# A change to a kernel

A Trainium2 kernel in Tile. Each change is traced through the code before it is run; then its result is given, and at the end why.

## The inputs

From the reference program:

~~~python
D_MODEL = 2048
BATCH = 1
SEQ = 128
DEPTH = 2
DEC_BATCH = 1
DEC_SEQ = 128
PAST_LEN = 128
GRID_W = 64
HEAD_DIM = 128
NA_HEADS = 4
GQA_Q_HEADS = 8
GQA_KV_HEADS = 2
GQA_GROUP = GQA_Q_HEADS // GQA_KV_HEADS
DIFF_HEADS = 4
DIFF_QK_DIM = HEAD_DIM // 2
NA_KH = 8
NA_KW = 16
NA_QC = NA_KW
NA_CB = 2 * NA_KW
Q_BLOCK = 128
D_FF = 4 * D_MODEL
ROPE_THETA = 10000.0
EPS = 1e-6
N_MOD = 6
NEG_BIG = -1e30
NA_W = NA_HEADS * HEAD_DIM
GQA_QW = GQA_Q_HEADS * HEAD_DIM
GQA_KVW = GQA_KV_HEADS * HEAD_DIM
DIFF_W = DIFF_HEADS * HEAD_DIM
D_IN = 3 * NA_W + GQA_QW + 2 * GQA_KVW + 3 * DIFF_W
D_MIX = NA_W + GQA_QW + DIFF_W
IN_SPLITS = (NA_W, 2 * NA_W, 3 * NA_W,
             3 * NA_W + GQA_QW,
             3 * NA_W + GQA_QW + GQA_KVW,
             3 * NA_W + GQA_QW + 2 * GQA_KVW,
             3 * NA_W + GQA_QW + 2 * GQA_KVW + DIFF_W,
             3 * NA_W + GQA_QW + 2 * GQA_KVW + 2 * DIFF_W)
kernel_name = "hybrid_diffusion_prefix_trunk_step"
~~~

The reference program's inputs, by name, type and shape:

~~~text
x_prompt: float32 [1, 128, 2048]
x_sample: float32 [1, 128, 2048]
c: float32 [1, 2048]
cache_na_k: float32 [1, 2, 128, 4, 128]
cache_na_v: float32 [1, 2, 128, 4, 128]
cache_gqa_k: float32 [1, 2, 128, 2, 128]
cache_gqa_v: float32 [1, 2, 128, 2, 128]
cache_diff_k: float32 [1, 2, 128, 4, 128]
cache_diff_v: float32 [1, 2, 128, 4, 128]
c_ctx: float32 [2048]
w_ada: float32 [2, 2048, 12288]
b_ada: float32 [2, 12288]
norm_g: float32 [2, 4, 2048]
w_in: float32 [2, 2048, 4608]
w_out: float32 [2, 2048, 2048]
na_rpb: float32 [2, 4, 15, 31]
gqa_q_g: float32 [2, 128]
gqa_k_g: float32 [2, 128]
diff_lam: float32 [2, 4, 64]
diff_g: float32 [2, 128]
w_up: float32 [2, 2048, 8192]
w_down: float32 [2, 8192, 2048]
~~~

## The kernel

This version passes the check below. Parts that the changes do not touch are left out, as marked.

~~~python
import math
from contextlib import ExitStack
import numpy as np
import concourse.bass as bass
import concourse.tile as tile
from concourse import mybir
from concourse._compat import with_exitstack
F32 = mybir.dt.float32
F32R = mybir.dt.float32r
AF = mybir.ActivationFunctionType
ALU = mybir.AluOpType
AX = mybir.AxisListType
PSUM = bass.MemoryType.PSUM
DRAM = bass.MemoryType.DRAM
L = 2
D = 2048
P = 128
# ... lines 18 to 33 stand in the diff
        for ab, pos in enumerate((t // 64, t % 64)):
            ang = (pos.astype(np.float32)[:, None] * inv[None, :]).astype(np.float32)
            cs, sn = np.cos(ang).astype(np.float32), np.sin(ang).astype(np.float32)
            o = 2 * half * ab
            c[:, co + o:co + o + half] = cs
            c[:, co + o + half:co + o + 2 * half] = cs
            c[:, so + o:so + o + half] = -sn
# ... lines 41 to 44 left out
    c[:, C_MK:C_MK + 64] = np.where((kc >= ws) & (kc < ws + 16), np.float32(0.0), np.float32(NEG))
    return c
@with_exitstack
def trunk(ctx: ExitStack, tc: tile.TileContext, I, O):
    nc = tc.nc
    pe, act, dve, pool = nc.tensor, nc.scalar, nc.vector, nc.gpsimd
    const = ctx.enter_context(tc.tile_pool(name="const", bufs=1))
    wp = ctx.enter_context(tc.tile_pool(name="wp", bufs=1))
    sp = ctx.enter_context(tc.tile_pool(name="sp", bufs=1))
    ps = ctx.enter_context(tc.tile_pool(name="ps", bufs=1, space=PSUM))
    dp = ctx.enter_context(tc.tile_pool(name="dp", bufs=1, space=DRAM))
# ... lines 56 to 65 stand in the diff
    hf = const.tile([P, 8], F32, name="hf")
    mods = [[const.tile([P, KT, 2], F32, name=f"mod{l}_{i}") for i in range(4)] for l in range(L)]
# ... lines 68 to 74 stand in the diff
        dve.tensor_scalar(out, ss, 1.0 / n, EPS, ALU.mult, ALU.add)
        pool.tensor_tensor(out, out, hf[:, 0:width], ALU.pow)
# ... lines 77 to 92 stand in the diff
    def ada_mm(l, sec, blk, kq, raw):
        if kq == 0:
            ada_live["ps"] = ps.tile([P, 512], F32, tag="ada", bufs=1, name="ada")
        pa = ada_live["ps"]
        for g in range(4):
            pe.matmul(pa[32 * g:32 * g + 32, :], sT[:, 4 * kq + g, :], raw[:, g * 512:(g + 1) * 512],
                      start=(kq == 0), stop=(kq == 3), tile_position=(0, 32 * g))
        if kq == 3:
            pt = sb([P, 512], "pt")
            act.activation(pt, pa, AF.Copy)
            fast.append(ada_post(l, sec, blk, pt))
    gcs = {}
    def ada_post(l, sec, blk, pt):
        if sec in (2, 5):
            w = 0 if sec == 2 else 1
# ... lines 108 to 124 stand in the diff
            for j in range(4):
                tr(m[:, j * P:(j + 1) * P], pt[:, j * P:(j + 1) * P])
            yield
            w = 0 if sec < 3 else 1
            is_sc = sec in (1, 4)
            dst = mods[l][2 * w + (0 if is_sc else 1)]
            red = st1[:, 0:8].rearrange("p (j v) -> p j v", v=2)
            dve.tensor_reduce(red, m.rearrange("p (j g c) -> p j c g", g=4, c=32)[:, :, 0:2, :], AX.X, ALU.add)
            k0 = 4 * blk
            for v in range(2):
                b = baT[:, l, 16 * sec + k0:16 * sec + k0 + 4]
                o = dst[:, k0:k0 + 4, v]
                if is_sc:
                    dve.scalar_tensor_tensor(o, red[:, :, v], 1.0, b, ALU.add, ALU.add)
                    dve.tensor_tensor(o, o, ngT[:, l, 2 * w, k0:k0 + 4], ALU.mult)
# ... lines 140 to 252 stand in the diff
            return tiles[k // 4][:, k % 4, p, s * P:(s + 1) * P]
        return f
    def rope(v, heads, d):
# ... lines 256 to 263 stand in the diff
        v5 = v.rearrange("p (h a i k) -> p h a i k", h=heads, a=2, i=2)
        u5 = u[:, 0:w].rearrange("p (h a i k) -> p h a i k", h=heads, a=2, i=2)
        sv = cs[:, so:so + d].rearrange("p (a i k) -> p a i k", a=2, i=2)
        for i in range(2):
            sbc = sv[:, :, i, :].unsqueeze(1).to_broadcast([P, heads, 2, hd])
            dve.tensor_tensor(u5[:, :, :, i, :], v5[:, :, :, 1 - i, :], sbc, ALU.mult)
        dve.tensor_tensor(v, t[:, 0:w], u[:, 0:w], ALU.add)
# ... lines 271 to 277 stand in the diff
        yield
        rstd(r[:, 0:2 * heads], r[:, 0:2 * heads], P, 2 * heads)
        yield
        for s in range(2):
            for h in range(heads):
                c = slice(h * P, (h + 1) * P)
                i = s * heads + h
                dve.scalar_tensor_tensor(v[:, s, c], v[:, s, c], r[:, i:i + 1], g, ALU.mult, ALU.mult)
    def transposed(dst, src, n, scale=None):
        m = psm()
        for j in range(n):
            tr(m[:, j * P:(j + 1) * P], src[:, j * P:(j + 1) * P])
        yield
        mv = m[:, 0:n * P].rearrange("p (j q) -> p j q", j=n)
# ... lines 292 to 298 stand in the diff
        hi = sub[:, :, 0, s * P:(s + 1) * P]
        act.activation(hi, mv, AF.Copy)
        dve.tensor_tensor(sub[:, :, 1, s * P:(s + 1) * P], mv, hi.bitcast(F32), ALU.subtract)
    def softmax_unit(s, qT, kT, vs, sub, bias):
        nch = 1 + s
        keys = P * nch
        wk = sb([P, 2, 4, 256], "big", 5)
        pr, pT = wk[:, 0], wk[:, 1].rearrange("p h k -> p (h k)").rearrange("p (c n) -> p c n", c=2)
        hb = 4 // nch
        nm, sm = st2(), st2()
# ... lines 309 to 316 left out
        for b in range(nch):
            mv = ms[b].rearrange("p (h k) -> p h k", k=keys)
            if bias and s == 1:
                dve.tensor_tensor(mv[:, :, 0:P], mv[:, :, 0:P], biasB[:, b * hb:(b + 1) * hb, :], ALU.add)
            dve.tensor_reduce(nm[:, b * hb:(b + 1) * hb], mv, AX.X, ALU.max, negate=True)
        yield
        for b in range(nch):
            for i in range(hb):
                h = b * hb + i
                act.activation(pr[:, h, 0:keys], ms[b][:, i * keys:(i + 1) * keys], AF.Exp, bias=nm[:, h:h + 1],
                               accum_out=sm[:, h:h + 1])
        yield
        dve.reciprocal(sm[:, 0:4], sm[:, 0:4])
        for h in range(4):
            dve.tensor_scalar(pr[:, h, 0:keys], pr[:, h, 0:keys], sm[:, h:h + 1], None, ALU.mult)
        yield
        ms = []
        for c in range(nch):
            m = psm()
            ms.append(m)
            for h in range(4):
                tr(m[:, h * P:(h + 1) * P], pr[:, h, c * P:(c + 1) * P])
        yield
        for c in range(nch):
            if c == 0:
                act.activation(pT[:, c], ms[c], AF.Copy)
# ... lines 343 to 346 left out
        if vs(0, None) is not None:
# ... lines 348 to 350 left out
            for h in range(4):
                for c in range(nch):
                    pe.matmul(m[:, h * P:(h + 1) * P], vs(c, h), pT[:, c, h * P:(h + 1) * P],
                              start=(c == 0), stop=(c == nch - 1))
        yield
        split_out(sub, s, m)
    def gqa(l, stq, stk, oT):
# ... lines 358 to 366 stand in the diff
        yield from transposed(kT[:, 0:2, :], stk[:, 0, 0, 0:256], 2)
        yield from transposed(kT[:, 4:8:2, :], stk[:, 1, 0, 0:256], 2)
        yield from transposed(kT[:, 5:9:2, :], ck[:, 0:256], 2)
        for n in range(2):
            yield from head_norm(stq[:, :, n, :], 4, qg)
            rope(stq[:, 1, n, :], 4, 128)
            yield
            qT = [sb([P, 4, P], "qT", 2) for _ in range(2)]
            for s in range(2):
                yield from transposed(qT[s], stq[:, s, n, :], 4, P ** -0.5)
            for s in range(2):
# ... lines 378 to 380 left out
                        return kT[:, n, :]
                    return kT[:, 4 + 2 * n:6 + 2 * n, :].rearrange("p c k -> p (c k)")
                def vf(c, h):
                    if c == 0:
                        return stk[:, s, 0, 256 + n * P:256 + (n + 1) * P]
                    return cv[:, n * P:(n + 1) * P]
                yield from softmax_unit(s, qT[s], kf, vf, oT[1 + n], False)
# ... lines 388 to 395 stand in the diff
        yield from transposed(kT[:, 0:4, :], st01[:, 0, 1, :], 4)
        yield from transposed(kv[:, :, 0, :], st01[:, 1, 1, :], 4)
        yield from transposed(kv[:, :, 1, :], ck, 4)
        qT = [sb([P, 4, P], "qT", 2) for _ in range(2)]
        for s in range(2):
            yield from transposed(qT[s], st01[:, s, 0, :], 4, P ** -0.5)
        for s in range(2):
# ... lines 403 to 407 left out
            def vf(c, h):
                if h is None:
                    return None
                if c == 0:
                    return st2_[:, s, 0, h * P:(h + 1) * P]
                return cv[:, h * P:(h + 1) * P]
            yield from softmax_unit(s, qT[s], kf, vf, oT[0], True)
    def diff(l, stq, stkv, oT):
# ... lines 416 to 423 stand in the diff
        kT = sb([P, 12, P], "kT")
        kv = kT[:, 4:12, :].rearrange("p (h c) k -> p h c k", c=2)
        yield from transposed(kT[:, 0:4, :], stkv[:, 0, 0, :], 4)
        yield from transposed(kv[:, :, 0, :], stkv[:, 1, 0, :], 4)
        yield from transposed(kv[:, :, 1, :], ck, 4)
        qT = [sb([P, 4, P], "qT", 2) for _ in range(2)]
        for s in range(2):
            yield from transposed(qT[s], stq[:, s, 1, :], 4, 64 ** -0.5)
        for s in range(2):
# ... lines 433 to 436 left out
            wk = sb([P, 2, 4, 256], "big", 5)
            pr = [wk[:, 0], wk[:, 1]]
            for b in range(nch):
                ms = [psm() for _ in range(2)]
                for i in range(hb):
                    h = b * hb + i
                    for mp in range(2):
                        r = slice(64 * mp, 64 * mp + 64)
# ... lines 445 to 448 left out
                nm, sm = st2(), st2()
                for mp in range(2):
                    mv = ms[mp].rearrange("p (h k) -> p h k", k=keys)
                    dve.tensor_reduce(nm[:, 4 * mp:4 * mp + hb], mv, AX.X, ALU.max, negate=True)
                yield
                for mp in range(2):
                    for i in range(hb):
                        act.activation(pr[mp][:, b * hb + i, 0:keys], ms[mp][:, i * keys:(i + 1) * keys], AF.Exp,
                                       bias=nm[:, 4 * mp + i:4 * mp + i + 1],
                                       accum_out=sm[:, 4 * mp + i:4 * mp + i + 1])
# ... lines 459 to 461 left out
                dve.tensor_scalar(sm[:, 4:4 + hb], sm[:, 4:4 + hb], lam, None, ALU.mult)
                for i in range(hb):
                    h = b * hb + i
                    dve.tensor_scalar(pr[1][:, h, 0:keys], pr[1][:, h, 0:keys], sm[:, 4 + i:5 + i], None, ALU.mult)
                    dve.scalar_tensor_tensor(pr[0][:, h, 0:keys], pr[0][:, h, 0:keys], sm[:, i:i + 1],
                                             pr[1][:, h, 0:keys], ALU.mult, ALU.subtract)
# ... lines 468 to 470 left out
            for c in range(nch):
                m = psm()
                ms.append(m)
                for h in range(4):
                    tr(m[:, h * P:(h + 1) * P], pr[0][:, h, c * P:(c + 1) * P])
            yield
            for c in range(nch):
                if c == 0:
                    act.activation(pT[:, c], ms[c], AF.Copy)
                else:
                    dve.tensor_copy(pT[:, c], ms[c])
            yield
            m = psm()
            for h in range(4):
                hc = slice(h * P, (h + 1) * P)
                for c in range(nch):
                    v = stkv[:, s, 1, hc] if c == 0 else cv[:, hc]
# ... lines 488 to 499 stand in the diff
            yield
            m = psm()
            for h in range(4):
                tr(m[:, h * P:(h + 1) * P], o[:, h * P:(h + 1) * P])
            yield
            split_out(oT[3], s, m)
# ... lines 506 to 515 stand in the diff
        r = st2()
        dve.tensor_reduce(r[:, 0:2], pv, AX.X, ALU.add)
# ... lines 518 to 532 stand in the diff
    fast, slow = [], []
    def step_list(lst, n):
        for _ in range(n):
            if not lst:
                return
            try:
                next(lst[0])
# ... lines 540 to 545 left out
    def call(fn):
        items.append(("call", fn))
    def ada_items(l, secblks):
        return [("ada", I["w_ada"][l, sec * 4 + blk, kq], (l, sec, blk, kq)) for sec, blk in secblks for kq in range(4)]
    def modblocks(w):
        return [(3 * w + i, f) for f in range(4) for i in range(2)]
    def gateblocks(w):
        return [(3 * w + 2, b) for b in range(4)]
    def weave(trunk_items, fill, tail=0):
        nf = len(fill) - tail
        nt = sum(1 for i in trunk_items if i[0] == "t")
        t = used = 0
        for it in trunk_items:
            items.append(it)
            if it[0] == "t":
                t += 1
                while used < nf and used * nt < t * nf:
                    items.append(fill[used])
                    used += 1
        items.extend(fill[used:])
    def tchunks(src, base, n, grp, kts_of, pre=None):
        out = []
        for c in range(n):
            kts = kts_of(c)
# ... lines 570 to 584 stand in the diff
            S["oT"] = [sb([P, 4, 2, 256], "big", 5, F32R) for _ in range(4)]
        def start_gqa(S=S, l=l):
            S["g_gqa"] = gqa(l, S["34"], S["56"], S["oT"])
            slow.append(S["g_gqa"])
        def start_diff(S=S, l=l):
            S["g_diff"] = diff(l, S["56"], S["78"], S["oT"])
            slow.append(S["g_diff"])
        def start_na(S=S, l=l):
            S["g_na"] = na(l, S["01"], S["2"], S["oT"])
            slow.append(S["g_na"])
        xl = lhs_of(XT)
        k2 = lambda c: [2 * c, 2 * c + 1]
# ... lines 597 to 641 stand in the diff
            rest += tchunks(I["w_out"][l], 8 * nh, 8, Group(2, KT, o_lhs(), wout_done(nh)), ko, need)
        weave(rest, fill, 3)
        def after_attn(S=S, l=l):
            drain_fast()
            new_xt()
            residual(S["rows"], ssA[0], False)
# ... lines 648 to 668 stand in the diff
                c = slice(nt * 512, (nt + 1) * 512)
                rw = M["rows"][s]
                if q == 0:
# ... lines 672 to 679 stand in the diff
            return f
        rest = []
# ... lines 682 to 694 stand in the diff
        call(after_mlp)
    def drain_fast():
        while fast:
            step_list(fast, 1)
    chunks = [it for it in items if it[0] != "call"]
    raws = {}
    state = {"dma": 0, "live": 0, "split": 0}
    subs = [(i, j) for i, it in enumerate(chunks) if it[0] == "t" for j in range(2)]
    sub_no = {}
    for k, v in enumerate(subs):
        sub_no[v] = k
    splits = {}
    def issue():
        while state["dma"] < len(chunks) and state["live"] < NRAW:
            i = state["dma"]
            r = wp.tile([P, 2048], F32, tag="raw", bufs=NRAW, name="raw")
# ... lines 711 to 714 left out
    def split_to(k):
        while state["split"] <= min(k, len(subs) - 1):
# ... lines 717 to 720 left out
            wh = wp.tile([P, 1024], F32R, tag="wh", bufs=NW, name="wh")
            wl = wp.tile([P, 1024], F32R, tag="wl", bufs=NW, name="wl")
            act.activation(wh, r, AF.Copy)
            dve.tensor_tensor(wl, r, wh.bitcast(F32), ALU.subtract)
            splits[(i, j)] = (wh, wl)
# ... lines 726 to 731 left out
    for it in items:
        if it[0] == "call":
            it[1]()
            continue
        issue()
        if it[0] == "ada":
            l, sec, blk, kq = it[2]
            r = raws.pop(ci)
            ada_mm(l, sec, blk, kq, r)
            state["live"] -= 1
            issue()
            step_list(fast, 1)
# ... lines 744 to 753 stand in the diff
    drain_fast()
def _f(a):
    return np.ascontiguousarray(a)
def _layout(v):
    g = {}
    g["consts"] = _consts()
    g["xp"] = _f(v["x_prompt"].reshape(P, D))
    g["xs"] = _f(v["x_sample"].reshape(P, D))
    g["cT"] = _f(np.stack([v["c_ctx"].reshape(KT, P).T, v["c"].reshape(KT, P).T], 1))
    ba, ng = v["b_ada"], v["norm_g"]
    g["baT"] = _f(ba.reshape(L, 96, P).transpose(2, 0, 1))
    g["ngT"] = _f(ng.reshape(L, 4, KT, P).transpose(3, 0, 1, 2))
# ... lines 766 to 772 stand in the diff
    g["qg"], g["kg"], g["dg"] = _f(v["gqa_q_g"]), _f(v["gqa_k_g"]), _f(v["diff_g"])
    g["lam"] = _f(v["diff_lam"].reshape(L, 256))
    g["rpb"] = _f(v["na_rpb"][:, :, 6:9, :].reshape(L, 12, 31))
    for a, b in (("c_na_k", "cache_na_k"), ("c_na_v", "cache_na_v"), ("c_gqa_k", "cache_gqa_k"),
                 ("c_gqa_v", "cache_gqa_v"), ("c_diff_k", "cache_diff_k"), ("c_diff_v", "cache_diff_v")):
        g[a] = _f(v[b].reshape(L, P, -1))
    def tiles(w, kt):
        l, k, n = w.shape
        return w.reshape(l, k // (P * kt), kt, P, n).transpose(0, 1, 3, 2, 4).reshape(l, k // (P * kt), P, kt * n)
    wa = v["w_ada"].reshape(L, 4, 4, P, 24, 512).transpose(0, 4, 1, 3, 2, 5)
    g["w_ada"] = _f(wa.reshape(L, 24, 4, P, 2048))
    wi = v["w_in"]
    g["w_in"] = _f(np.concatenate(
        [tiles(wi[:, :, o:o + 1024], 2) for o in (1536, 2560, 3584, 0)] + [tiles(wi[:, :, 1024:1536], 4)], 1))
    wo = np.concatenate([v["w_out"][:, 512:], v["w_out"][:, :512]], 1)
    g["w_out"] = _f(np.concatenate([tiles(wo[:, :, o:o + 1024], 2) for o in (0, 1024)], 1))
    g["w_up"] = _f(np.concatenate([tiles(v["w_up"][:, :, o:o + 512], 4) for o in range(0, 8192, 512)], 1))
    g["w_down"] = _f(np.concatenate(
        [tiles(v["w_down"][:, k:k + 2048, o:o + 1024], 2) for k in range(0, 8192, 2048) for o in (0, 1024)], 1))
    return g
# ... lines 793 to 800 stand in the diff
    nc = bacc.Bacc("TRN2", target_bir_lowering=False, num_devices=1)
    arrays = {k + "_in": a for k, a in _layout({k: np.asarray(a) for k, a in inputs.items()}).items()}
    I = {k[:-3]: nc.dram_tensor(k, a.shape, mybir.dt.from_np(a.dtype), kind="ExternalInput").ap()
         for k, a in arrays.items()}
    O = {k: nc.dram_tensor(k + "_out", s, F32, kind="ExternalOutput").ap() for k, s in _OUTS.items()}
    with tile.TileContext(nc) as tc:
        build(tc, I, O)
    r = run_bass_kernel_spmd(nc, [arrays], core_ids=[0]).results[0]
    o = {k: r[k + "_out"] for k in _OUTS}
    kv = [o[k].reshape(1, L, P, -1, 128) for k in ("nk", "nv", "gk", "gv", "dk", "dv")]
    return (o["yp"].reshape(1, P, D), o["ys"].reshape(1, P, D)) + tuple(kv)
~~~

## The check

Each version is built for the chip and then run in the instruction-level simulator with its race detector on. The run must end, and the outputs must be finite and agree with the reference within bounds. A version can fail by a data race, a semaphore race, a deadlock, NaN or inf, wrong values, a read of memory that it has not written, or a refusal by the build. The simulator fills memory that was never written with NaN and refuses most reads of bytes that still belong to an earlier tile. Tile gives a tile its slot at its first write; tiles of one tag take their slots in the order in which the code first writes them, while other ready work may be reordered; a deadlock over slots is found when the kernel is built.

## Change 1, to the kernel above

~~~diff
--- before.py
+++ after.py
@@ -18,16 +18,22 @@
 KT = D // P
 EPS = 1e-6
 NEG = -1e30
-NRAW = 3
+NRAW = 5
 NW = 3
-C_ID, C_SEL, C_SV, C_GC, C_GS, C_DC, C_DS, C_MK, C_END = 0, 128, 160, 416, 544, 672, 736, 800, 864
+NTMP = 3
+NB = 4
+NACC = 4
+N3, N2 = 8, 16
+C_ID, C_SEL, C_GC, C_GS, C_DC, C_DS, C_MK, C_LO, C_SV, C_END = 0, 128, 160, 288, 416, 480, 544, 608, 609, 865
 def _consts():
     c = np.zeros((P, C_END), np.float32)
     c[:, C_ID:C_ID + P] = np.eye(P, dtype=np.float32)
     for g in range(4):
         for v in range(2):
-            c[32 * g + v, C_SEL + v] = 1.0
-            c[32 * g + v, C_SV + P * v:C_SV + P * (v + 1)] = 1.0
+            c[32 * g + v, C_SEL + v] = c[32 * g + v, C_SEL + 2 + v] = 1.0
+            for r in (v, 2 + v):
+                c[32 * g + r, C_SV + P * v:C_SV + P * (v + 1)] = 1.0
+            c[32 * g + 2 + v, C_LO] = -1.0
     t = np.arange(P)
     for half, co, so in ((32, C_GC, C_GS), (16, C_DC, C_DS)):
         inv = (np.float32(10000.0) ** (-np.arange(half, dtype=np.float32) / np.float32(half))).astype(np.float32)
@@ -56,10 +62,12 @@
     def sb(shape, tag, bufs=1, dt=F32):
         return sp.tile(shape, dt, tag=tag, bufs=bufs, name=tag)
     def psm():
-        return ps.tile([P, 512], F32, tag="m", bufs=2, name="m")
-    cs = const.tile([P, C_END], F32, name="cs")
+        return ps.tile([P, 512], F32, tag="m", bufs=7 - NACC, name="m")
+    cs = const.tile([P, C_SV], F32, name="cs")
     ident = cs[:, C_ID:C_ID + P]
-    x = [const.tile([P, D], F32, name=f"x{s}") for s in range(2)]
+    sv = const.tile([P, 2 * P], F32R, name="sv")
+    x = [None, None]
+    xd = [I["xp"], I["xs"]]
     sT = const.tile([P, KT, 32], F32, name="sT")
     baT = const.tile([P, L, 96], F32, name="baT")
     ngT = const.tile([P, L, 4, KT], F32, name="ngT")
@@ -68,7 +76,6 @@
     biasB = const.tile([P, 4, P], F32, name="biasB")
     bcs = const.tile([P, 3, P], F32, name="bcs")
     lam = const.tile([P, 1], F32, name="lam")
-    rz = const.tile([12, 127], F32, name="rz")
     ssA = [const.tile([P, 2, 4], F32, name=f"ssA{i}") for i in range(2)]
     st1 = const.tile([P, 8], F32, name="st1")
     def rstd(out, ss, n, width):
@@ -77,16 +84,16 @@
     def tr(out, in_):
         pe.transpose(out, in_, ident)
     def startup():
-        nc.scalar.dma_start(cs, I["consts"])
         cT = sb([P, 2, KT], "cT")
         nc.scalar.dma_start(cT, I["cT"])
+        nc.scalar.dma_start(cs, I["consts"][:, 0:C_SV])
+        svf = sb([P, 512], "tmp", NTMP)
+        nc.scalar.dma_start(svf[:, 0:2 * P], I["consts"][:, C_SV:C_END])
         nc.scalar.dma_start(baT, I["baT"])
         nc.scalar.dma_start(ngT, I["ngT"])
-        for s in range(2):
-            nc.scalar.dma_start(x[s], I["xp" if s == 0 else "xs"])
+        act.activation(sv, svf[:, 0:2 * P], AF.Copy)
         dve.memset(sT, 0.0)
         dve.memset(hf, -0.5)
-        dve.memset(rz, 0.0)
         for v in range(2):
             act.activation(sT[:, :, v], cT[:, v, :], AF.Silu)
     ada_live = {}
@@ -108,17 +115,20 @@
             if blk == 0:
                 gb = sb([P, 512], "gb")
                 gg = sb([P, 512], "gg")
-                pool.dma_start(gb, I["gb"][l, w])
-                pool.dma_start(gg, I["gg"][l, w])
-                gcs[(l, w)] = (sb([P, 512], "gc"), gb, gg)
+                nc.sync.dma_start(gb, I["gb"][l, w])
+                nc.sync.dma_start(gg, I["gg"][l, w])
+                gcs[(l, w)] = (sb([P, 512], "gc", dt=F32R), gb, gg)
             gc, gb, gg = gcs[(l, w)]
             yield
             m = psm()
             r = slice(32 * blk, 32 * blk + 32)
             pe.matmul(m[r, :], cs[:, C_SEL:C_SEL + 32], pt, start=True, stop=True, tile_position=(0, 32 * blk))
             yield
-            dve.tensor_tensor(gc[r, :], m[r, :], gb[r, :], ALU.add)
-            dve.tensor_tensor(gc[r, :], gc[r, :], gg[r, :], ALU.mult)
+            t, h = sb([P, 512], "tmp", NTMP), sb([P, 512], "tmp", NTMP, F32R)
+            dve.tensor_tensor(t[r, :], m[r, :], gb[r, :], ALU.add)
+            dve.tensor_tensor(t[r, :], t[r, :], gg[r, :], ALU.mult)
+            act.activation(h[r, :], t[r, :], AF.Copy)
+            dve.scalar_tensor_tensor(gc[r, :], h[r, :].bitcast(F32), cs[r, C_LO:C_LO + 1], t[r, :], ALU.mult, ALU.add)
         else:
             yield
             m = psm()
@@ -140,113 +150,143 @@
                 else:
                     dve.tensor_tensor(o, red[:, :, v], b, ALU.add)
     XT = [None] * 4
-    xn = [None, None]
+    xr = [None, None]
+    nt = [None]
     def new_xt():
         for f in range(4):
             XT[f] = sb([P, 4, 2, 256], f"XT{f}", dt=F32R)
     def make_xt(l, w, f):
         scl, sh = mods[l][2 * w], mods[l][2 * w + 1]
-        for s in range(2):
+        c = slice(512 * f, 512 * f + 512)
+        for s in range(2):
+            r = xr[s][:, s:s + 1]
+            xn, t = nt[0][:, 2 * s], nt[0][:, 2 * s + 1]
+            if s == 0:
+                dve.tensor_scalar(xn, x[s][:, c], r, None, ALU.mult)
+            else:
+                act.activation(xn, x[s][:, c], AF.Copy, scale=r)
             m = psm()
             for j in range(4):
                 k = 4 * f + j
-                tr(m[:, j * P:(j + 1) * P], xn[s][:, k * P:(k + 1) * P])
-            t = sb([P, 512], "tmp", 2)
+                tr(m[:, j * P:(j + 1) * P], xn[:, j * P:(j + 1) * P])
+            step = 2 if f == 0 else 4
             for j in range(4):
                 k = 4 * f + j
-                dve.tensor_scalar(t[:, j * P:(j + 1) * P], m[:, j * P:(j + 1) * P],
-                                  scl[:, k, s:s + 1], sh[:, k, s:s + 1], ALU.mult, ALU.add)
-            tv = t.rearrange("p (j q) -> p j q", j=4)
-            hi = XT[f][:, :, 0, s * P:(s + 1) * P]
-            act.activation(hi, tv, AF.Copy)
-            dve.tensor_tensor(XT[f][:, :, 1, s * P:(s + 1) * P], tv, hi.bitcast(F32), ALU.subtract)
+                jc = slice(j * P, (j + 1) * P)
+                if s == 0:
+                    dve.tensor_scalar(t[:, jc], m[:, jc], scl[:, k, s:s + 1], sh[:, k, s:s + 1], ALU.mult, ALU.add)
+                else:
+                    act.activation(t[:, jc], m[:, jc], AF.Identity, bias=sh[:, k, s:s + 1], scale=scl[:, k, s:s + 1])
+                if (j + 1) % step == 0:
+                    j0 = j + 1 - step
+                    tv = t[:, j0 * P:(j + 1) * P].rearrange("p (j q) -> p j q", j=step)
+                    hi = XT[f][:, j0:j + 1, 0, s * P:(s + 1) * P]
+                    act.activation(hi, tv, AF.Copy)
+                    dve.tensor_tensor(XT[f][:, j0:j + 1, 1, s * P:(s + 1) * P], tv, hi.bitcast(F32), ALU.subtract)
     def pre_norm_first():
-        r = st2()
-        for s in range(2):
-            xn[s] = sb([P, D], "stg", 4)
-            act.activation(xn[s], x[s], AF.Square, accum_out=r[:, s:s + 1])
-        rstd(r[:, 0:2], r[:, 0:2], D, 2)
-        for s in range(2):
+        nt[0] = sb([P, 4, 512], "big", 5)
+        for s in range(2):
+            x[s] = sb([P, D], "big", 5)
+            nc.sync.dma_start(x[s], xd[s])
+        for s in range(2):
+            r = st2()
+            ss2 = st2()
             for n in range(4):
-                c = slice(n * 512, (n + 1) * 512)
-                dve.tensor_scalar(xn[s][:, c], x[s][:, c], r[:, s:s + 1], None, ALU.mult)
+                j = sb([P, 512], "tmp", NTMP)
+                act.activation(j, x[s][:, 512 * n:512 * n + 512], AF.Square, accum_out=ss2[:, n:n + 1])
+            dve.tensor_reduce(r[:, s:s + 1], ss2[:, 0:4], AX.X, ALU.add)
+            rstd(r[:, s:s + 1], r[:, s:s + 1], D, 1)
+            xr[s] = r
     def st2():
-        return sb([P, 8], "st2", 4)
+        return sb([P, 8], "st2", 8)
     def gate_bc(l, w, s, n):
         m = psm()
         gc = gcs[(l, w)][0]
         r = slice(32 * n, 32 * n + 32)
-        pe.matmul(m, cs[r, C_SV + P * s:C_SV + P * (s + 1)], gc[r, :], start=True, stop=True,
+        pe.matmul(m, sv[r, P * s:P * (s + 1)], gc[r, :], start=True, stop=True,
                   tile_position=(32 * n, 0))
         return m
+    def store_x():
+        for s in range(2):
+            xd[s] = dp.tile([P, D], F32, tag="xd", bufs=4, name="xd")
+            nc.sync.dma_start(xd[s], x[s])
+    def load_x():
+        for s in range(2):
+            x[s] = sb([P, D], "stg", 4)
+            nc.sync.dma_start(x[s], xd[s])
     def residual(rows, ss, last):
-        r = st2()
-        dve.tensor_reduce(r[:, 0:2], ss, AX.X, ALU.add)
-        rstd(r[:, 0:2], r[:, 0:2], D, 2)
-        ss2 = st2()
-        for n in range(4):
-            for s in range(2):
+        if not last:
+            nt[0] = sb([P, 4, 512], "big", 5)
+        for s in range(2):
+            r = st2()
+            dve.tensor_reduce(r[:, 0:1], ss[:, s, :], AX.X, ALU.add)
+            rstd(r[:, 0:1], r[:, 0:1], D, 1)
+            ss2 = st2()
+            for n in range(4):
                 c = slice(n * 512, (n + 1) * 512)
-                dve.scalar_tensor_tensor(x[s][:, c], rows[s][:, c], r[:, s:s + 1], x[s][:, c], ALU.mult, ALU.add)
+                dve.scalar_tensor_tensor(x[s][:, c], rows[s][:, c], r[:, 0:1], x[s][:, c], ALU.mult, ALU.add)
                 if last:
                     nc.sync.dma_start(O["yp" if s == 0 else "ys"][:, c], x[s][:, c])
                 else:
-                    act.activation(rows[s][:, c], x[s][:, c], AF.Square, accum_out=ss2[:, 4 * s + n:4 * s + n + 1])
-        if last:
-            return
-        r2 = st2()
-        dve.tensor_reduce(r2[:, 0:2], ss2.rearrange("p (s n) -> p s n", s=2), AX.X, ALU.add)
-        rstd(r2[:, 0:2], r2[:, 0:2], D, 2)
-        for n in range(4):
-            for s in range(2):
-                c = slice(n * 512, (n + 1) * 512)
-                dve.tensor_scalar(rows[s][:, c], x[s][:, c], r2[:, s:s + 1], None, ALU.mult)
-        xn[0], xn[1] = rows
+                    act.activation(rows[s][:, c], x[s][:, c], AF.Square, accum_out=ss2[:, n:n + 1])
+            if not last:
+                xr[s] = st2()
+                dve.tensor_reduce(xr[s][:, s:s + 1], ss2[:, 0:4], AX.X, ALU.add)
+                rstd(xr[s][:, s:s + 1], xr[s][:, s:s + 1], D, 1)
     class Group:
-        def __init__(self, ntile, nk, lhs, done):
+        def __init__(self, ntile, nk, lhs, done, seg=None):
             self.n, self.nk, self.lhs, self.done = ntile, nk, lhs, done
+            self.seg = nk if seg is None else seg
             self.acc = None
             self.cnt = 0
-        def sub(self, kts, wh, wl):
-            cols = 512 * self.n
+        def run(self, steps):
             if self.acc is None:
-                self.acc = [[ps.tile([P, 512], F32, tag="acc", bufs=5, name="acc") for _ in range(self.n)]
+                self.acc = [[ps.tile([P, 512], F32, tag="acc", bufs=NACC, name="acc") for _ in range(self.n)]
                             for _ in range(2)]
-            for j, kt in enumerate(kts):
-                first, last = self.cnt == 0, self.cnt == self.nk - 1
-                for s in range(2):
-                    xh, xl = self.lhs(kt, s, 0), self.lhs(kt, s, 1)
-                    for n in range(self.n):
-                        c = slice(j * cols + n * 512, j * cols + (n + 1) * 512)
-                        a = self.acc[s][n]
+            q, i0 = divmod(self.cnt, self.seg)
+            end = i0 + len(steps) == self.seg
+            for s in range(2):
+                for n in range(self.n):
+                    a = self.acc[s][n]
+                    for i, (kt, wh, wl) in enumerate(steps):
+                        first, last = i0 + i == 0, i0 + i == self.seg - 1
+                        c = slice(n * 512, (n + 1) * 512)
+                        xh, xl = self.lhs(kt, s, 0), self.lhs(kt, s, 1)
                         pe.matmul(a, xh, wh[:, c], start=first, stop=False)
                         pe.matmul(a, xh, wl[:, c], start=False, stop=False)
                         pe.matmul(a, xl, wh[:, c], start=False, stop=last)
-                        if last:
-                            self.done(s, n, a)
-                self.cnt += 1
+                    if end:
+                        self.done(s, n, a, q)
+            self.cnt += len(steps)
+            if end:
+                self.acc = None
+        def left(self):
+            return self.seg - self.cnt % self.seg
     class UpGroup:
         def __init__(self, done):
             self.done = done
             self.acc = None
             self.cnt = 0
-        def sub(self, kts, wh, wl):
+        n = 1
+        def run(self, steps):
             if self.acc is None:
-                self.acc = [ps.tile([P, 512], F32, tag="acc", bufs=5, name="acc") for _ in range(4)]
-            for j, kt in enumerate(kts):
-                first, last = self.cnt == 0, self.cnt == KT - 1
-                xf = XT[kt // 4][:, kt % 4].rearrange("p h t -> p (h t)")
-                for f in range(4):
-                    c = slice(j * 512 + f * P, j * 512 + (f + 1) * P)
-                    a = self.acc[f]
-                    if first:
-                        pe.matmul(a, wh[:, c], xf, start=True, stop=False)
-                    pe.matmul(a[:, 0:256], wl[:, c], xf[:, 0:256], start=False, stop=False)
-                    if not first:
-                        pe.matmul(a, wh[:, c], xf, start=False, stop=last)
-                    if last:
-                        self.done(f, a)
-                self.cnt += 1
+                self.acc = [ps.tile([P, 512], F32, tag="acc", bufs=NACC, name="acc") for _ in range(2)]
+            end = self.cnt + len(steps) == KT
+            for f in range(4):
+                a = self.acc[f // 2][:, f % 2 * 256:f % 2 * 256 + 256]
+                c = slice(f * P, (f + 1) * P)
+                for i, (kt, wh, wl) in enumerate(steps):
+                    first = f % 2 == 0 and self.cnt + i == 0
+                    last = f % 2 == 1 and self.cnt + i == KT - 1
+                    xh, xl = XT[kt // 4][:, kt % 4, 0, :], XT[kt // 4][:, kt % 4, 1, :]
+                    pe.matmul(a, wh[:, c], xh, start=first, stop=False)
+                    pe.matmul(a, wh[:, c], xl, start=False, stop=False)
+                    pe.matmul(a, wl[:, c], xh, start=False, stop=last)
+                if end and f % 2:
+                    self.done(f // 2, self.acc[f // 2])
+            self.cnt += len(steps)
+        def left(self):
+            return KT - self.cnt
     def lhs_of(tiles, base=0):
         def f(kt, s, p):
             k = kt - base
@@ -256,8 +296,8 @@
         hd = d // 4
         co, so = (C_GC, C_GS) if d == 128 else (C_DC, C_DS)
         w = heads * d
-        t = sb([P, 512], "tmp", 2)
-        u = sb([P, 512], "tmp", 2)
+        t = sb([P, 512], "tmp", NTMP)
+        u = sb([P, 512], "tmp", NTMP)
         cb = cs[:, co:co + d].unsqueeze(1).to_broadcast([P, heads, d])
         dve.tensor_tensor(t[:, 0:w].rearrange("p (h d) -> p h d", h=heads), v.rearrange("p (h d) -> p h d", h=heads),
                           cb, ALU.mult)
@@ -271,7 +311,7 @@
     def head_norm(v, heads, g):
         r = st2()
         for s in range(2):
-            j = sb([P, 512], "tmp", 2)
+            j = sb([P, 512], "tmp", NTMP)
             act.activation(j[:, 0:heads * P], v[:, s, :], AF.Square)
             dve.tensor_reduce(r[:, s * heads:(s + 1) * heads], j[:, 0:heads * P].rearrange("p (h d) -> p h d", h=heads),
                               AX.X, ALU.add)
@@ -292,7 +332,7 @@
         act.activation(dst, mv, AF.Copy, scale=1.0 if scale is None else scale)
     def load_cache(nm, l, w):
         t = sb([P, 512], "ck" if nm.endswith("k") else "cv")
-        pool.dma_start(t[:, 0:w], I[nm][l])
+        nc.sync.dma_start(t[:, 0:w], I[nm][l])
         return t
     def split_out(sub, s, m):
         mv = m.rearrange("p (j q) -> p j q", j=4)
@@ -358,9 +398,9 @@
         qg, kg = bcs[:, 0, :], bcs[:, 1, :]
         ck = load_cache("c_gqa_k", l, 256)
         cv = load_cache("c_gqa_v", l, 256)
-        pool.dma_start(O["gv"][l], stk[:, 0, 0, 256:512])
+        nc.sync.dma_start(O["gv"][l], stk[:, 0, 0, 256:512])
         yield from head_norm(stk[:, :, 0, 0:256], 2, kg)
-        pool.dma_start(O["gk"][l], stk[:, 0, 0, 0:256])
+        nc.sync.dma_start(O["gk"][l], stk[:, 0, 0, 0:256])
         rope(stk[:, 1, 0, 0:256], 2, 128)
         yield
         kT = sb([P, 12, P], "kT")
@@ -388,8 +428,8 @@
     def na(l, st01, st2_, oT):
         ck = load_cache("c_na_k", l, 512)
         cv = load_cache("c_na_v", l, 512)
-        pool.dma_start(O["nk"][l], st01[:, 0, 1, :])
-        pool.dma_start(O["nv"][l], st2_[:, 0, 0, :])
+        nc.sync.dma_start(O["nk"][l], st01[:, 0, 1, :])
+        nc.sync.dma_start(O["nv"][l], st2_[:, 0, 0, :])
         kT = sb([P, 12, P], "kT")
         kv = kT[:, 4:12, :].rearrange("p (h c) k -> p h c k", c=2)
         yield
@@ -416,8 +456,8 @@
         ck = load_cache("c_diff_k", l, 512)
         cv = load_cache("c_diff_v", l, 512)
         dg = bcs[:, 2, :]
-        pool.dma_start(O["dk"][l], stkv[:, 0, 0, :])
-        pool.dma_start(O["dv"][l], stkv[:, 0, 1, :])
+        nc.sync.dma_start(O["dk"][l], stkv[:, 0, 0, :])
+        nc.sync.dma_start(O["dv"][l], stkv[:, 0, 1, :])
         rope(stkv[:, 1, 0, :], 8, 64)
         yield
         rope(stq[:, 1, 1, :], 8, 64)
@@ -488,12 +528,12 @@
                     pe.matmul(m[:, hc], pT[:, c, hc], v, start=(c == 0), stop=(c == nch - 1))
             yield
             r = st2()
-            o = sb([P, 512], "tmp", 2)
+            o = sb([P, 512], "tmp", NTMP)
             act.activation(o, m, AF.Square)
             dve.tensor_reduce(r[:, 0:4], o.rearrange("p (h d) -> p h d", h=4), AX.X, ALU.add)
             rstd(r[:, 0:4], r[:, 0:4], P, 4)
             yield
-            o = sb([P, 512], "tmp", 2)
+            o = sb([P, 512], "tmp", NTMP)
             for h in range(4):
                 hc = slice(h * P, (h + 1) * P)
                 dve.scalar_tensor_tensor(o[:, hc], m[:, hc], r[:, h:h + 1], dg, ALU.mult, ALU.mult)
@@ -506,10 +546,11 @@
     def layer_consts(l):
         li = 0.8 - 0.6 * math.exp(-0.3 * l)
         for i, nm in enumerate(("qg", "kg", "dg")):
-            pool.dma_start(bcs[:, i, :], I[nm][l:l + 1, :].to_broadcast([P, P]))
+            nc.sync.dma_start(bcs[:, i, :], I[nm][l:l + 1, :].to_broadcast([P, P]))
         dve.tensor_scalar(bcs[:, 2, :], bcs[:, 2, :], 1.0 - li, None, ALU.mult)
-        lf = sb([P, 512], "tmp", 2)
-        pool.dma_start(lf[:, 0:256], I["lam"][l:l + 1, :].to_broadcast([P, 256]))
+        tg = ("big", 5) if l == 0 else ("stg", 4)
+        lf = sb([P, 512], *tg)
+        nc.sync.dma_start(lf[:, 0:256], I["lam"][l:l + 1, :].to_broadcast([P, 256]))
         lv = lf[:, 0:256].rearrange("p (a b d) -> p a b d", a=2, b=2)
         pv = lf[:, 256:384].rearrange("p (a d) -> p a d", a=2)
         dve.tensor_tensor(pv, lv[:, :, 0, :], lv[:, :, 1, :], ALU.mult)
@@ -518,15 +559,17 @@
         act.activation(r[:, 0:2], r[:, 0:2], AF.Exp)
         dve.tensor_tensor(lam, r[:, 0:1], r[:, 1:2], ALU.subtract)
         dve.tensor_scalar(lam, lam, li, None, ALU.add)
-        pool.dma_start(rz[:, 48:79], I["rpb"][l])
+        rz = lf[0:12, 384:511]
+        dve.memset(rz, 0.0)
+        nc.sync.dma_start(rz[:, 48:79], I["rpb"][l])
         sc = dp.tile([12, 64, 127], F32, tag="rpbz", bufs=1, name="rpbz")
-        pool.dma_start(sc, rz.unsqueeze(1).to_broadcast([12, 64, 127]))
+        nc.sync.dma_start(sc, rz.unsqueeze(1).to_broadcast([12, 64, 127]))
         for rq in range(2):
             for rk in range(2):
                 row = rk - rq + 1
                 b0 = sc[row:row + 1, 0, 63:127]
                 src = bass.AP(tensor=b0.tensor, offset=b0.offset, ap=[[126, 64], [3 * 64 * 127, 4], [1, 64]])
-                pool.dma_start(biasB[rq * 64:(rq + 1) * 64, :, rk * 64:(rk + 1) * 64], src)
+                nc.sync.dma_start(biasB[rq * 64:(rq + 1) * 64, :, rk * 64:(rk + 1) * 64], src)
         bv = biasB.rearrange("p h (r c) -> p (h r) c", r=2)
         dve.tensor_tensor(bv, bv, cs[:, C_MK:C_MK + 64].unsqueeze(1).to_broadcast([P, 8, 64]), ALU.add)
     items = []
@@ -570,15 +613,18 @@
             h = len(kts) // 2
             out.append(("t", src[base + c], grp, (kts[:h], kts[h:]), pre if pre is None else pre(kts)))
         return out
-    fill_next = []
     for l in range(L):
         S = {}
-        def stg_done(key, ntile, after=None, S=S):
-            def f(s, n, a):
+        def stg_done(key, ntile, after=None, S=S, nseg=4 if l == 0 else 1):
+            def f(s, n, a, q):
                 if key not in S:
                     S[key] = sb([P, 2, ntile, 512], "stg", 4)
-                act.activation(S[key][:, s, n, :], a, AF.Copy)
-                if s == 1 and n == ntile - 1 and after is not None:
+                o = S[key][:, s, n, :]
+                if q == 0:
+                    act.activation(o, a, AF.Copy)
+                else:
+                    dve.tensor_tensor(o, o, a, ALU.add)
+                if s == 1 and n == ntile - 1 and q == nseg - 1 and after is not None:
                     after()
             return f
         def begin(S=S):
@@ -597,45 +643,55 @@
         k4 = lambda c: [4 * c + i for i in range(4)]
         wi = I["w_in"][l]
         call(new_xt)
-        call(lambda l=l: layer_consts(l))
         call(begin)
-        gA = Group(2, KT, xl, stg_done("34", 2))
-        cA = tchunks(wi, 0, 8, gA, k2)
+        after = {"34": None, "56": start_gqa, "78": start_diff, "01": None}
+        gr = [Group(2, KT, xl, stg_done(key, 2, after[key]), 4 if l == 0 else None) for key in after]
+        cG = [tchunks(wi, 8 * i, 8, g, k2) for i, g in enumerate(gr)]
+        g2 = Group(1, KT, xl, stg_done("2", 1, start_na, nseg=1))
+        c2 = tchunks(wi, 32, 4, g2, k4)
+        fill = ada_items(l, gateblocks(0) + modblocks(1) if l == 0 else modblocks(1) + gateblocks(0))
         if l == 0:
             items.insert(0, ("call", startup))
+            a0 = ada_items(l, [(0, 0), (1, 0)])
+            items.extend(a0[:3])
             call(pre_norm_first)
+            items.extend(a0[3:])
             for f in range(4):
-                items.extend(ada_items(l, [(0, f), (1, f)]))
                 call(lambda f=f: (drain_fast(), make_xt(0, 0, f)))
-                items.extend(cA[2 * f:2 * f + 2])
-            rest = []
-            fill = ada_items(l, gateblocks(0) + modblocks(1))
+                ch = [c for cg in cG for c in cg[2 * f:2 * f + 2]]
+                if f == 1:
+                    call(lambda l=l: layer_consts(l))
+                if f < 3:
+                    weave(ch, ada_items(l, [(0, f + 1), (1, f + 1)]))
+                else:
+                    weave(ch, fill[:N3])
+            weave(c2, fill[N3:N2])
+            rest, fill = [], fill[N2:]
         else:
             for f in range(4):
                 call(lambda f=f: make_xt(1, 0, f))
-                items.extend(fill_next[f * len(fill_next) // 4:(f + 1) * len(fill_next) // 4])
-            rest = list(cA)
-            fill = ada_items(l, gateblocks(0) + modblocks(1))
-        rest += tchunks(wi, 8, 8, Group(2, KT, xl, stg_done("56", 2, start_gqa)), k2)
-        rest += tchunks(wi, 16, 8, Group(2, KT, xl, stg_done("78", 2, start_diff)), k2)
-        rest += tchunks(wi, 24, 8, Group(2, KT, xl, stg_done("01", 2)), k2)
-        rest += tchunks(wi, 32, 4, Group(1, KT, xl, stg_done("2", 1, start_na)), k4)
+            items.extend(fill[:NB])
+            fill = fill[NB:]
+            cG[0].insert(3, ("call", store_x))
+            rest = [c for cg in cG for c in cg] + c2
         def o_lhs(S=S):
             return lambda kt, s, p: S["oT"][kt // 4][:, kt % 4, p, s * P:(s + 1) * P]
         def need(kts, S=S):
             g = "g_na" if kts[0] < 4 else ("g_gqa" if kts[0] < 12 else "g_diff")
             return lambda: drain(S[g])
         def wout_done(nh, S=S, l=l):
-            def f(s, n, a):
+            def f(s, n, a, _):
                 if "rows" not in S:
                     S["rows"] = [sb([P, D], "stg", 4) for _ in range(2)]
                 nt = 2 * nh + n
                 c = slice(nt * 512, (nt + 1) * 512)
-                j = sb([P, 512], "tmp", 2)
+                j = sb([P, 512], "tmp", NTMP)
                 act.activation(j, a, AF.Square, accum_out=ssA[0][:, s, nt:nt + 1])
                 m = gate_bc(l, 0, s, nt)
                 act.activation(S["rows"][s][:, c], a, AF.Copy)
                 dve.tensor_tensor(S["rows"][s][:, c], S["rows"][s][:, c], m, ALU.mult)
+                if (nt, s) == (1, 1):
+                    load_x()
             return f
         ko = lambda c: [(2 * c + 4) % KT, (2 * c + 5) % KT]
         for nh in range(2):
@@ -648,21 +704,25 @@
         call(after_attn)
         for f in range(4):
             call(lambda f=f, l=l: make_xt(l, 1, f))
+        fill = ada_items(l, gateblocks(1))
+        items.extend(fill[:NB])
+        fill = fill[NB:]
         M = {"a": [None] * 16}
         def up_done(g, M=M):
             def f(i, a):
                 if i == 0:
                     M["a"][g] = sb([P, 4, 2, 256], "big", 5, F32R)
                 A = M["a"][g]
-                t = sb([P, 512], "tmp", 2)
-                dve.tensor_copy(t[:, 0:256], a[:, 0:256])
-                dve.tensor_tensor(t[:, 0:256], t[:, 0:256], a[:, 256:512], ALU.add)
-                dve.scalar_tensor_tensor(t[:, 256:512], t[:, 0:256], 0.0, t[:, 0:256], ALU.max, ALU.mult)
-                act.activation(A[:, i, 0, :], t[:, 256:512], AF.Copy)
-                dve.tensor_tensor(A[:, i, 1, :], t[:, 256:512], A[:, i, 0, :].bitcast(F32), ALU.subtract)
+                t = sb([P, 512], "tmp", NTMP)
+                act.activation(t, a, AF.Relu)
+                act.activation(t, t, AF.Square)
+                hi = A[:, 2 * i:2 * i + 2, 0, :]
+                tv = t.rearrange("p (f q) -> p f q", f=2)
+                act.activation(hi, tv, AF.Copy)
+                dve.tensor_tensor(A[:, 2 * i:2 * i + 2, 1, :], tv, hi.bitcast(F32), ALU.subtract)
             return f
         def down_done(q, nh, M=M, l=l):
-            def f(s, n, a):
+            def f(s, n, a, _):
                 if "rows" not in M:
                     M["rows"] = [sb([P, D], "stg", 4) for _ in range(2)]
                 nt = 2 * nh + n
@@ -672,8 +732,10 @@
                     act.activation(rw[:, c], a, AF.Copy)
                 else:
                     dve.tensor_tensor(rw[:, c], rw[:, c], a, ALU.add)
+                if (q, nt, s) == (3, 1, 1):
+                    load_x()
                 if q == 3:
-                    j = sb([P, 512], "tmp", 2)
+                    j = sb([P, 512], "tmp", NTMP)
                     act.activation(j, rw[:, c], AF.Square, accum_out=ssA[1][:, s, nt:nt + 1])
                     m = gate_bc(l, 1, s, nt)
                     dve.tensor_tensor(rw[:, c], rw[:, c], m, ALU.mult)
@@ -682,13 +744,17 @@
         for q in range(4):
             for g in range(4):
                 rest += tchunks(I["w_up"][l], 4 * (4 * q + g), 4, UpGroup(up_done(4 * q + g)), k4)
+                if q == g == 0:
+                    rest.insert(3, ("call", store_x))
             for nh in range(2):
                 al = lambda kt, s, p, M=M, q=q: M["a"][4 * q + kt // 4][:, kt % 4, p, s * P:(s + 1) * P]
                 rest += tchunks(I["w_down"][l], 16 * q + 8 * nh, 8, Group(2, KT, al, down_done(q, nh)), k2)
-        fill = ada_items(l, gateblocks(1))
         if l + 1 < L:
             fill += ada_items(l + 1, modblocks(0))
-        weave(rest, fill, 0)
+        weave(rest[:64], fill[:len(fill) // 2], 0)
+        if l + 1 < L:
+            call(lambda l=l: layer_consts(l + 1))
+        weave(rest[64:], fill[len(fill) // 2:], 0)
         def after_mlp(M=M, l=l):
             drain_fast()
             residual(M["rows"], ssA[1], l == L - 1)
@@ -744,10 +810,19 @@
         else:
             if it[4] is not None:
                 it[4]()
+            g, ksub = it[2], it[3]
+            w = 512 * g.n
+            whole = g.left() == 2 * len(ksub[0])
+            steps = []
             for j in range(2):
                 split_to(sub_no[(ci, j)] + NW - 1)
                 wh, wl = splits.pop((ci, j))
-                it[2].sub(it[3][j], wh, wl)
+                steps += [(kt, wh[:, i * w:(i + 1) * w], wl[:, i * w:(i + 1) * w]) for i, kt in enumerate(ksub[j])]
+                if not whole:
+                    g.run(steps)
+                    steps = []
+                elif j == 1:
+                    g.run(steps)
                 step_list(fast, 1)
                 step_list(slow, 2)
         ci += 1
@@ -766,7 +841,7 @@
     gb = np.zeros((L, 2, 4, 32, 512), np.float32)
     gg = np.zeros((L, 2, 4, 32, 512), np.float32)
     for w in range(2):
-        for r in range(2):
+        for r in range(4):
             gb[:, w, :, r] = ba.reshape(L, 6, 4, 512)[:, 2 + 3 * w]
             gg[:, w, :, r] = ng.reshape(L, 4, 4, 512)[:, 1 + 2 * w]
     g["gb"], g["gg"] = gb.reshape(L, 2, P, 512), gg.reshape(L, 2, P, 512)
@@ -793,8 +868,7 @@
 _OUTS = {"yp": (P, D), "ys": (P, D), "nk": (L, P, 512), "nv": (L, P, 512), "gk": (L, P, 256), "gv": (L, P, 256),
          "dk": (L, P, 512), "dv": (L, P, 512)}
 def build(tc, I, O):
-    if True:
-        trunk(tc, I, O)
+    trunk(tc, I, O)
 def kernel(**inputs):
     import concourse.bacc as bacc
     from concourse.bass_utils import run_bass_kernel_spmd
~~~

### Trace

**Step 1, the diff in order.**
- Constants: `NRAW` 5, `NTMP`, `NB=4`, `NACC=4`, `N3, N2 = 8, 16`. The const columns move, with `C_LO` and rows 2+v added.
- `psm` has `7 - NACC` = 3 banks. `cs` is cut at `C_SV`, `sv` is new, and `x` leaves the const pool.
- `startup`: `svf` goes through tag `tmp` into `sv`.
- `ada_post`: `gc` becomes F32R and holds hi and lo rows.
- `make_xt`, `pre_norm_first` and `residual`: `nt[0]` in `big`, `xr` per stream.
- `store_x`/`load_x`: DRAM tag `xd` and tag `stg`.
- `Group.run` and `UpGroup.run`: segments, and two f blocks in one bank.
- The pool DMAs move to `nc.sync`. `layer_consts` puts `lf` in `big` or `stg`, with `rz` inside it.
- Schedule: layer 0 interleaves four groups. Layer 1 has a new `fill` order.
- Main loop: `whole`, `steps`. `_layout` fills four rows of gb and gg.

**Step 2, space.** The growth is small but the total is near the limit, so bytes are added.
- raw 40960, wh and wl 24576, big 40960, stg 32768, XT 32768: 172032.
- tmp 6144, gb/gg/gc 6144, pt 2048, kT 6144, ck/cv 4096, qT 4096, cT 128, st2 256: 201088.
- const: cs 2436, sv 1024, sT 2048, baT 768, ngT 512, hf 32, mods 1024, biasB 2048, bcs 1536, lam 4, ssA 64, st1 32: 11528.

The total is 212616, plus about 56 of padding, against the about 208 KiB that the Trainium skill's SBUF page leaves usable. It fits, as far as the printed tags go. PSUM is acc 4 + m 3 + ada 1 = 8 banks.

**Step 3, gate values.** Does hi plus lo rebuild t? `C_SEL` gives rows v and 2+v the same sum, and gb and gg are filled for r in 0..3. With `C_LO` 0, row v becomes t rounded to F32R. With -1, row 2+v becomes t - h. `sv` has ones in both rows, so `gate_bc` sums hi + lo. Rows 4 to 31 have gg = 0. All `dve` operands of block blk start at partition 32·blk, so no quadrant mismatch arises.

**Step 4, UpGroup bits.** f=0 and f=1 share a bank. `first` is true only for f even at count 0. That start clears the whole 2 KiB bank, as the Trainium skill's PSUM page says, and f=1's first matmul then finds clear bits and overwrites columns 256..511. f=0 has finished its steps for this call; later calls add to both without start. `done` comes after f=1 and f=3. Correct.

**Step 5, segments.** With seg = 4, each of `cG[i][2f:2f+2]` brings 2 k-tiles per chunk, so one segment is exactly two chunks. At the second, `left()` is 2 and `2 * len(ksub[0])` is 2, so both steps run together and `end` is true. `acc` goes to None and four new banks follow four released ones. q = 0 copies and q = 1..3 add. `after()` fires at q = 3 only. Closed.

**Step 6, slots.** `big` in layer 0: nt, x0, x1, lf are four of five, dead before attention writes `wk` and oT (1 + 4). `stg`: 34, 56, 78, 01 take four, and "2" takes the slot of "34". That slot frees when gqa has transposed its last stq slice, which needs no acc bank. Then rows 2 + x 2 = 4, with `load_x` at (1, 1), after `need` drained na. In layer 0's MLP, x is stored after three chunks, M rows take two slots, lf one, and it is dead before `load_x` at (3,1,1). `xd` is allocated six times, the first pair read before the fifth. No cycle appears.

**Step 7, layer 0 ada order.** Before `make_xt(0,0,f)`, blocks (0,f) and (1,f) are issued and `drain_fast` runs. `fill` begins with the gate's 16 items: 8 are woven in at f=3 and 8 with `c2`. Gate blocks 0..3 are therefore issued before any w_out chunk, and `gc` is full when `gate_bc(0, 0, ...)` reads it.

**Step 8, layer 1 ada order.** The line reads `... else modblocks(1) + gateblocks(0)`. Are the gate blocks still ahead of `wout_done`? `modblocks(1)` is 8 blocks, 32 items; the gate is 16 more, 48 in all. `fill[:NB]` takes 4, leaving 44: indices 0..27 are mod, gate block 0 is 28..31, block 1 is 32..35, block 2 is 36..39, block 3 is 40..43.

`rest` has 32 + 4 + 16 = 52 "t" chunks, and `weave(rest, fill, 3)` gives nf = 41. An item is issued while `used * 52 < t * 41`.
- t = 1: 0 < 41, index 0 goes.
- t = 40: 1640; index 31 (31·52 = 1612) goes, so block 0 completes and its post creates `gcs[(1, 0)]` and writes rows 0..31 within the next two chunks.
- t = 43: 1763; index 33 (1716) has gone, index 34 (1768) has not.
- t = 44 is the last chunk of nh = 0. `items.append(it)` places it before its fills. Its `end` calls `self.done(s, n, a, q)`, hence `gate_bc(1, 0, 0, 1)`.

**Step 9, what that read meets.** `gate_bc` takes `gc[r, :]` with r = 32..63. Those rows are written only by the post of block 1, queued at kq == 3, index 35, which needs 1820 < 41t, so t = 45. The matmul is traced before the write exists, so the tracked dependency can only make the later write wait for the read. Tag `gc` has one slot, last used by `gcs[(0, 1)]`, so rows 32..63 hold bytes of that earlier tile.

**Step 10, does anything force block 1 earlier?** `need` drains attention generators and could not issue ada chunks. `drain_fast` comes in `after_attn`, too late, and could not issue ada chunks anyway. Block 3 fares worse: indices 41..43 are the tail, emitted by `items.extend(fill[used:])` after every w_out chunk, while nt = 3 is read at t = 52. The order is fixed in the Python list, on every schedule.

**Step 11, the rest.** Layer 1's `gateblocks(1)` leads its MLP fill and its 12 leftover items are woven from the first half on, with the read only at q = 3, so that is early enough. `layer_consts(1)` rewrites bcs and biasB after attention 0 in traced order. The lines of `drain` and of the split loop are left out; nothing rests on them.

**Step 12, weighing.** The one certain fault is layer 1's attention gate: w_out's nh = 0 result is gated with gc rows that block 1 has not yet produced in the new tile. The expected first failure is a refused read of bytes that belong to the earlier `gc` tile. Were that read let through, stale gate values would give wrong numbers.

Verdict before the run: it reads memory that it has not written, or goes out of bounds (chance of passing: 4 in 100).

### Result

The version read memory that it had not written, or went out of bounds.

~~~text
RuntimeError: Attempt to read data for sbuf tensor gc_12713 (id: 1638) accessed memory that's potentially conflicting with
  - gc_3682 (line 63, id: 532)
~~~

## Trying a fix

Steps 8 to 10 found this fault: `gc_12713` (id 1638) is layer 1's attention gate tile, read by `gate_bc` before its rows are produced. `gc_3682` (line 63, id 532) is the earlier tile in the single `gc` slot. The gate items must come first.

~~~diff
--- before.py
+++ after.py
@@ -650,5 +650,5 @@
         g2 = Group(1, KT, xl, stg_done("2", 1, start_na, nseg=1))
         c2 = tchunks(wi, 32, 4, g2, k4)
-        fill = ada_items(l, gateblocks(0) + modblocks(1) if l == 0 else modblocks(1) + gateblocks(0))
+        fill = ada_items(l, gateblocks(0) + modblocks(1))
         if l == 0:
             items.insert(0, ("call", startup))
~~~

After `fill[:NB]`, layer 1 keeps 12 gate items; index 11 is issued at t = 14 (572 < 574), well before the read at t = 44. The three tail items become mod items, and `after_attn` drains their posts before `make_xt(1, 1, f)`. No tile is added. Layer 1's MLP gate ends at t = 55 of the second 65 chunks, before its read at 65. A later hidden fault, or a slot cycle from the new order, remains the risk. Chance of passing: 88 in 100.

The patched version passed the check.

The run confirms the order: with layer 1's gate items first, `gate_bc` meets written rows and no slot cycle appears. The check alone shows this; the patched version was not run on a chip. The patch cures the fault by restoring one line's order, which takes back the part of the change that issued layer 1's mod blocks first. The MLP gate order needs no mend: its items end before their reads. Blocks 0 and 1 of that gate are already read at t = 57 of the second 65 chunks; the read at 65 is that of blocks 2 and 3, and only block 3 ends as late as t = 55.

## Why change 1 failed

The rule that decides the case is in the code: a gate block's post must be traced before the `gate_bc` that reads its rows. The refusal rule is the check's own. The kernel before the change put `gateblocks(0)` first, which protected the read. A chip would be harmed: by the code, the matmul would read an older layer's gate values and scale the rows wrongly (not run).

The trace in hindsight. The forecast before the first run was right. Steps 8 and 9 decided it, with step 10 ruling out any earlier write; their counts hold on a recount, and so does step 2's space total of 212616. The result settles that the read is refused before any stale value counts. Step 6's slot account leans partly on order across left-out lines, such as `drain`, so step 11's remark that nothing rests on them is false; the patched version has the same tags, so it bears that account out for this check.

To carry over. When a change reorders background work woven between chunks, compute at which chunk each item's last piece is issued and the write of its result is traced, and compare that with the chunk whose callback reads the result. Do this per block, because a tile written one block at a time can be partly filled when read.
